# A change to a kernel

A Trainium2 kernel in raw Bass. Each change is traced through the code before it is run; then its result is given, and at the end why.

## The inputs

From the reference program:

~~~python
D_MODEL = 1024
BATCH = 1
SEQ = 1024
DEPTH = 2
DEC_BATCH = 8
DEC_SEQ = 1
PAST_LEN = 4096
PAGE_SIZE = 128
HEAD_DIM = 64
A_WIDTH = D_MODEL // 2
CONV_W = 3
B_HEADS = (D_MODEL // 2) // HEAD_DIM
B_KV_HEADS = 2
SWA_WINDOW = 128
C_WIDTH = D_MODEL // 2
POOL_WINDOWS = (2, 4, 8, 16)
POOL_GROUPS = len(POOL_WINDOWS)
POOL_GC = C_WIDTH // POOL_GROUPS
POOL_PAD = max(POOL_WINDOWS) - 1
D_HEADS = (D_MODEL // 2) // HEAD_DIM
DIL_PATTERNS = ((128, 1), (512, 4), (2048, 16))
DIL_MAX_WINDOW = max(w for w, _ in DIL_PATTERNS)
MEM_LEN = 256
CA_HEADS = 4
CA_HEAD_DIM = D_MODEL // CA_HEADS
FFN_HIDDEN = -(-8 * D_MODEL // (3 * 256)) * 256
N_EVEN = (DEPTH + 1) // 2
N_ODD = DEPTH // 2
EVEN_IN = 3 * A_WIDTH + (B_HEADS + 2 * B_KV_HEADS) * HEAD_DIM
EVEN_SPLITS = (A_WIDTH, 2 * A_WIDTH, 3 * A_WIDTH, 3 * A_WIDTH + B_HEADS * HEAD_DIM,
               3 * A_WIDTH + (B_HEADS + B_KV_HEADS) * HEAD_DIM)
EVEN_MIX = A_WIDTH + B_HEADS * HEAD_DIM
RMS_EPS = 1e-6
~~~

The reference program's inputs, by name, type and shape:

~~~text
x_prompt: float32 [1, 1024, 1024]
x_sample: float32 [8, 1, 1024]
mem_prompt: float32 [1, 256, 1024]
cache_conv: float32 [1, 8, 2, 512]
cache_swa_k: float32 [1, 8, 128, 2, 64]
cache_swa_v: float32 [1, 8, 128, 2, 64]
state_pool: float32 [1, 8, 15, 512]
cache_dil_k: float32 [1, 8, 2048, 8, 64]
cache_dil_v: float32 [1, 8, 2048, 8, 64]
cache_mem_k: float32 [2, 8, 256, 4, 256]
cache_mem_v: float32 [2, 8, 256, 4, 256]
norm_mix: float32 [2, 1024]
norm_ca: float32 [2, 1024]
norm_mem: float32 [2, 1024]
norm_ffn: float32 [2, 1024]
norm_final: float32 [1024]
w_in_even: float32 [1, 1024, 2304]
conv_w: float32 [1, 3, 512]
sinks: float32 [1, 8]
w_out_even: float32 [1, 1024, 1024]
w_in_odd: float32 [1, 1024, 2048]
pool_w: float32 [1, 4, 128, 128]
pool_scale: float32 [1, 512]
w_out_odd: float32 [1, 1024, 1024]
w_ca_q: float32 [2, 1024, 1024]
w_ca_kv: float32 [2, 1024, 2048]
w_ca_o: float32 [2, 1024, 1024]
w_ffn_in: float32 [2, 1024, 5632]
w_ffn_out: float32 [2, 2816, 1024]
~~~

## The kernel

This version passes the check below. Parts that the changes do not touch are left out, as marked.

~~~python
from contextlib import ExitStack
import numpy as np
import concourse.bass as bass
from concourse import mybir
F32 = mybir.dt.float32
F32R = mybir.dt.float32r
ALU = mybir.AluOpType
ACT = mybir.ActivationFunctionType
AX_X = mybir.AxisListType.X
P = 128
D = 1024
SEQ = 1024
# ... lines 13 to 22 left out
HEAD = 64
# ... lines 24 to 31 left out
QB = SEQ // P
# ... lines 33 to 35 left out
JOBS = {"swa": [(qb, (0, 1)) for qb in reversed(range(QB))],
        "mem": [(qb, (0,)) for qb in range(QB)]}
STRIDE = {"swa": 256, "mem": 256}
RING = {"swa": 3, "mem": 2}
BLOCK_ORDER = (0, 1, 2, 3, 4, 5, 6, 7)
CLASSES = 4
FAR = P // CLASSES
PIECES = [(qb, max(0, qb - 1), min(2, qb + 1), FAR * max(0, qb - 1)) for qb in BLOCK_ORDER]
SAMPLE_S = 5
SCORE_ORDER = list(range(SAMPLE_S)) + ["sample"] + list(range(SAMPLE_S, len(PIECES)))
HALVES = [2 if piece[3] else 1 for piece in PIECES] + [1]
P1_WIDTH = [max(P * piece[2] + piece[3] for piece in PIECES[slot::3]) for slot in range(3)]
def halves_until(k):
    return sum(HALVES[:len(PIECES) if k == "sample" else k])
def blocks_of(k, half):
    return range(-(-PIECES[k][3] // P) if half else PIECES[k][2])
def place_in_half(h, half, b):
    return 512 * half + 256 * h + P * b
def source_block(k, h, half, b):
    return P1_WIDTH[k % 3] * h + (0 if half else PIECES[k][3]) + P * b
BIAS_ORDER = SCORE_ORDER
# ... lines 57 to 128 left out
def job_events(n):
    return {e: n for e in ("scored", "peaked", "biased", "exped", "inverted", "normed", "turned", "turned_in",
                           "mixed", "mixed_out")} | {"drawn": 1, "redrawn": 1}
# ... lines 132 to 134 left out
def phases():
# ... lines 136 to 138 left out
    for l in range(2):
        out.append((f"norm_mix{l}", 1, 0, PER_NORM | ({} if l else {"mix_inverted": 3, "mix_spread": 3})))
        if l == 0:
            out.append(("kv0", 1, 2, {"v_turned": 1, "v_ready": 1}))
            out.append(("att0", PAIRS, 4, job_events(len(JOBS["swa"]) + 1)
                        | {"q_spread": 1, "sunk": len(JOBS["swa"]) + 1}))
        else:
            out.append(("pool1", 1, 4, {"delta_ready": 4, "pooled": 12, "pooled_out": 12}))
            out.append(("att1pre", 1, 1, {}))
            n = len(PIECES)
            for i in range(PAIRS):
# ... lines 150 to 156 stand in the diff
        out.append((f"norm_ca{l}", 1, 0, PER_NORM | MEM_NORM))
        out.append((f"crosspre{l}", 1, 1, {}))
        for h in range(CA_HEADS):
            out.append((f"cross{l}_{h}", 1, 6 if h < CA_HEADS - 1 else 5,
                        job_events(len(JOBS["mem"]) + 1) | {"q_spread": 1, "v_turned": 1, "v_ready": 1}))
        out.append((f"casplit{l}", 1, 0, {"hi_ready": 12, "lo_ready": 12}))
        out.append((f"caout{l}", 4, 2, {"squared": 6, "added": 6}))
        out.append((f"norm_ffn{l}", 1, 0, {"zeroed": 1, "summed": 1, "rooted": 1, "rsqrted": 3, "col_inverted": 1, "col_scaled": 1,
# ... lines 165 to 189 left out
CREDIT = {"unit_split": 2, "unit_started": 1, "freed_dve": 6, "peaked": 1, "exped": 1,
          "turned": 1, "mixed_out": 1, "added": 2}
N_UNITS = sum(turns * units for _, turns, units, _ in PHASES)
def at(event, phase, turn=0, k=0):
    base = CREDIT.get(event, 0)
    for name, turns, _, events in PHASES:
        per = events.get(event, 0)
        if name == phase:
            return turn * per + (base + k)
        base += turns * per
    raise KeyError(phase)
# ... lines 201 to 203 left out
def chunk_ready(source):
    def value(t, k):
# ... lines 206 to 210 left out
        return at("lo_ready", source, 0, pieces.index((t, k // 2)) + 1) if k % 2 == 0 else None
# ... lines 212 to 214 left out
def bank_wait(phase, turn, p):
# ... lines 216 to 218 left out
    bank = plan[p][0]
    before = [j for j in range(p - 1, -1, -1) if plan[j][0] == bank]
# ... lines 221 to 223 left out
    done = sum(w == who for _, w in plan[:j + 1])
    total = sum(w == who for _, w in plan)
# ... lines 226 to 266 left out
def key_blocks(kind, job):
    qb = JOBS[kind][job][0]
# ... lines 269 to 291 left out
def program(nc, dram):
    ctx = ExitStack()
    with ctx:
# ... lines 295 to 309 left out
        ident = place("ident", [P, P])
# ... lines 311 to 322 left out
        def over(*items, start=None):
            at_, out = start or region, []
# ... lines 325 to 353 left out
        bias1, inv1 = binv1[:, 0:4], binv1[:, 4:8]
# ... lines 355 to 417 left out
        lin3 = ctx.enter_context(nc.psum_tensor("linear", [P, 4 * 512], F32))
# ... lines 419 to 421 left out
        ps_o = lin3[:, 1536:2048]
# ... lines 423 to 437 left out
        sem = {n: ctx.enter_context(nc.semaphore(n)) for n in names}
# ... lines 439 to 496 left out
        def _(pool):
# ... lines 498 to 503 left out
            def high(out, src):
                pool.tensor_scalar(out, src, 1.0, 0.0, ALU.mult, ALU.add).then_inc(sem["hi_split"], 1)
# ... lines 506 to 594 left out
        def _(pe):
# ... lines 596 to 622 left out
            def begin(phase, t, chunks, hi, lo, slot, u=0):
# ... lines 624 to 626 left out
                if chunks[0] == 0:
# ... lines 628 to 630 left out
                    else:
                        pe.wait_ge(sem["peaked"], at("peaked", f"att1_{PAIRS - 1}", 0, len(PIECES) + 1))
# ... lines 633 to 658 left out
            def turn_values(phase, turn, k, v, n, new):
# ... lines 660 to 663 left out
                pe.transpose(ps_o[0:BATCH_S, 0:P], v[:, SEQ:TOK], ident[:]).then_inc(sem["v_turned"], 1)
            def attention_step(phase, turn, kind, q, k, vnat, vnew, qd, p, pt, ps, ks, vs, drawn, emptied, part=0, slots=None, turn_v=None):
# ... lines 666 to 668 left out
                def step(what, job):
                    s, t = jobs_before + order_s(kind, job), jobs_before + order_t(job, n)
                    if what == "S":
# ... lines 672 to 697 left out
                        else:
                            kb, nb = key_blocks(kind, job)
                            qb, heads = JOBS[kind][job]
# ... lines 701 to 709 left out
                    elif what == "T":
# ... lines 711 to 727 left out
                        mm.then_inc(sem["turned"], 1)
                    elif what == "R":
                        pe.wait_ge(sem["drawn"], at("drawn", phase, turn, part + 1))
# ... lines 731 to 734 left out
                    else:
                        if kind == "mem" and job == 0:
                            pe.wait_ge(sem["v_ready"], at("v_ready", phase, turn, part + 1))
                        pe.wait_ge(sem["turned_in"], at("turned_in", phase, turn, t + 1))
                        if job == n - 1:
                            pe.wait_ge(sem["drawn"], at("drawn", phase, turn, part + 1))
# ... lines 741 to 764 left out
                        else:
                            kb, nb = key_blocks(kind, job)
# ... lines 767 to 772 left out
                        mm.then_inc(sem["mixed"], 1)
# ... lines 774 to 807 left out
            def cross(l):
# ... lines 809 to 814 left out
                pe.matmul(ps_o[:, 0:MEM], ones[:], mem_sum[:], start=True, stop=True).then_inc(sem["mem_summed"], 1)
# ... lines 816 to 881 left out
            def ffn(l):
                def first_pair(ph, source):
                    norm = f"norm_ffn{l}"
                    def bank_free(b, t):
# ... lines 886 to 892 left out
                        elif b in (3, 6, 5):
                            pe.wait_ge(sem["freed_dve"], done + 2 * FIRST_READS.index({3: 1, 6: 0, 5: 3}[b]) + t + 1)
                    for b, part in FIRST_STEPS:
                        name = PRODUCTS[b]
                        if part == 0:
                            pe.wait_ge(sem["block_split"], at("block_split", ph, 0, FIRST_ORDER.index(b) + 1))
                        for t in range(2):
                            if part == 0:
                                bank_free(b, t)
                            for kp in (2 * part, 2 * part + 1):
                                if t == 0:
                                    pe.wait_ge(sem["combo_lo"], at("combo_lo", norm, 0, LO_ORDER.index((kp, name)) + 1))
# ... lines 905 to 924 left out
                def spread_roots(tiles):
                    pe.wait_ge(sem["freed_dve"], at("freed_dve", f"ffnpre{l}", 0, 2 * FIRST_READS.index(4) + 2))
# ... lines 927 to 959 left out
                def down_pair(g, u):
                    ph, y = f"ffndown{l}", y_split[g % 2]
                    for b, name in enumerate(PRODUCTS):
                        pe.wait_ge(sem["block_split"], at("block_split", ph, g, 7 * u + b + 1))
                        for m in range(2):
# ... lines 965 to 967 left out
                            for t in range(2):
                                tokens = slice(PART * t, PART * t + PART)
                                for kp in range(2):
                                    if u == 0 and m == 0 and t == 0:
                                        pe.wait_ge(sem["y_lo"], at("y_lo", ph, g, DOWN_SPLITS.index((name, kp)) + 1))
# ... lines 973 to 1004 left out
                def columns_of(t, squares, start=True, stop=True):
                    for j, o in enumerate(range(0, TILE, P)):
                        m = min(P, TILE - o)
                        mm = pe.matmul(final_columns[t][j][0:m, :], squares[:, o:o + m], ones[:, 0:1], start=start, stop=stop,
                                       skip_group_check=True)
# ... lines 1010 to 1059 left out
            def mix_columns(t):
# ... lines 1061 to 1066 left out
                for j, o in enumerate(range(a, b, P)):
                    m = min(P, b - o)
                    mm = pe.matmul(lin[5][0:m, 3 * j + t:3 * j + t + P], rs[:, o:o + m], ones[:], start=True, stop=True,
                                   skip_group_check=True)
# ... lines 1071 to 1153 left out
            def dilated(i):
# ... lines 1155 to 1157 left out
                def score(k):
                    pe.wait_ge(sem["peaked"], at("peaked", ph, 0, SCORE_ORDER.index(k)))
                    if k == "sample":
# ... lines 1161 to 1165 left out
                        for j, (o, w, a) in enumerate(todo):
                            mm = pe.matmul(o, w, a, start=(j < 4), stop=(j >= len(todo) - 4), skip_group_check=True)
                    else:
                        qb, kb, nb, far = PIECES[k]
                        pe.wait_ge(sem["freed_dve"], at("freed_dve", ph, 0, 3 if i == PAIRS - 1 else 4 if k == 0 else 6))
                        for of, start, end, step_ in (("far", 0, far * CLASSES, CLASSES), ("near", P * kb, P * kb + P * nb, 1)):
                            for h in range(2):
                                for r in range(CLASSES if end > start else 0):
                                    rows, first = slice(HEAD * h, HEAD * h + HEAD), start + (r if of == "far" else 0)
                                    to = 512 * h + (0 if of == "far" else far)
                                    mm = pe.matmul(ps_s[FAR * r:FAR * r + FAR, to:to + (end - start) // step_],
                                                   q1_of[i][rows, P * qb + r:P * qb + P:CLASSES], keys1[i][rows, first:end:step_],
                                                   start=True, stop=True, skip_group_check=True)
                    mm.then_inc(sem["scored"], 1)
                def turn(k):
                    pe.wait_ge(sem["exped"], at("exped", ph, 0, SCORE_ORDER.index(k) + 1))
                    done = halves_until(k)
                    if k == 0 and i < PAIRS - 1:
                        pe.wait_ge(sem["v_ready"], at("v_ready", ph, 0, 1))
                    if k == 0 and i == PAIRS - 1:
                        pe.wait_ge(sem["mixed_out"], at("mixed_out", ph))
                    if k == "sample":
                        pe.wait_ge(sem["normed"], at("normed", ph, 0, 1))
                        pe.wait_ge(sem["turned_in"], at("turned_in", ph, 0, done))
# ... lines 1190 to 1195 stand in the diff
                        for h in range(2):
                            for b in blocks_of(k, half):
# ... lines 1198 to 1208 stand in the diff
                        todo = [(to(b), pt1[:, row(m, b):row(m, b) + 32], vs[:, b, m, :]) for m in range(3) for b in range(BATCH_S)]
                        todo += [(to(b), pt1[0:BATCH_S, row(3, b):row(3, b) + 32], vnew1[:, :]) for b in range(BATCH_S)]
                        for j, (o, w, a) in enumerate(todo):
                            mm = pe.matmul(o, w, a, start=(j < 4), stop=(j >= len(todo) - 4), skip_group_check=True)
                        mm.then_inc(sem["mixed"], 1)
                        return
# ... lines 1215 to 1242 stand in the diff
                        score(k)
                    elif what == "T":
                        turn(k)
                    elif what == "V":
                        mix(k)
                    else:
                        pe.wait_ge(sem["drawn"], at("drawn", ph, 0, 1))
                        for b in range(2):
                            mm = pe.transpose(ps_t[:, P * b:P * b + P], drawn1[:, P * b:P * b + P], ident[:])
# ... lines 1252 to 1254 left out
            for i in range(PAIRS):
# ... lines 1256 to 1288 left out
                else:
                    pe.wait_ge(sem["turned_in"], at("turned_in", ph, 0, HALVES[0]))
# ... lines 1291 to 1310 left out
        def _(act):
            def past_waits():
                act.sem_inc(gate_sem["act"], 1)
            def copy(out, in_, **kw):
                return act.activation(out, in_, ACT.Copy, **kw)
# ... lines 1316 to 1323 left out
            def follow(source, turn, k, n, a, b, sq=None, banks=sq_banks):
# ... lines 1325 to 1332 left out
                if hi is not None:
                    copy(flat(hi[:, n, a:b]), flat(xs), scale=gain).then_inc(sem["hi_ready"], 1)
# ... lines 1335 to 1338 left out
            def high_piece(mix, hi, t, q):
                c, (a, b) = slice(2 * q, 2 * q + 2), TILES[t]
                copy(hi[:, c, a:b], mix[:, c, a:b]).then_inc(sem["hi_ready"], 1)
# ... lines 1342 to 1349 left out
            def values_in(vnat, vnew, phase, turn, k):
                act.wait_ge(sem["v_turned"], at("v_turned", phase, turn, k + 1))
                copy(vnat[:, :, :], ps_t[:, 0:1024].rearrange("p (b d) -> p b d", b=QB))
                copy(vnew[:, :], ps_o[0:BATCH_S, 0:P]).then_inc(sem["v_ready"], 1)
            def attention(phase, turn, kind, mix, chunk, p, pt, ps, drawn, part=0, values=None, store=None, ahead={}, redrawn=True):
                n = len(JOBS[kind])
                before = part * (n + 1)
                scale = 1.0 / 16.0 if kind == "mem" else 1.0 / 8.0
                nkb = {"swa": 1, "mem": 2}[kind]
                wide = 512 if kind == "mem" else 256
                for g, group in enumerate(groups(kind, emptying=True)):
                    if store and g == len(JOBS[kind]):
                        store()
                    for what, job in group:
# ... lines 1364 to 1369 left out
                        if what == "S":
                            act.wait_ge(sem["biased"], at("biased", phase, turn, s + 1))
                            if kind == "mem" and job != "sample" and job >= 2:
                                act.wait_ge(sem["turned"], at("turned", phase, turn, before + job - 1))
                            heads = (0,) if job == "sample" else JOBS[kind][job][1]
                            m = P
                            for u, h in enumerate(heads):
# ... lines 1377 to 1379 left out
                                else:
                                    at_ = STRIDE[kind] * u
# ... lines 1382 to 1393 left out
                        elif what == "T":
                            act.wait_ge(sem["turned"], at("turned", phase, turn, t + 1))
# ... lines 1396 to 1401 left out
                            mm.then_inc(sem["turned_in"], 1)
# ... lines 1403 to 1416 left out
                        elif job == "sample":
                            act.wait_ge(sem["mixed"], at("mixed", phase, turn, t + 1))
                            past_waits()
                            copy(drawn[:, 0:wide], ps_o[:, 0:wide]).then_inc(sem["drawn"], 1)
                        else:
                            act.wait_ge(sem["mixed"], at("mixed", phase, turn, t + 1))
# ... lines 1423 to 1426 left out
                            else:
                                qb, heads = JOBS[kind][job]
# ... lines 1429 to 1432 left out
            def cross(l):
# ... lines 1434 to 1441 left out
                for h in range(CA_HEADS):
# ... lines 1443 to 1449 left out
                    def values_turned():
# ... lines 1451 to 1454 left out
                        copy(vnatc[:, :, :], ps_t[:, 512:1024].rearrange("p (m d) -> p m d", m=2)).then_inc(sem["v_ready"], 1)
# ... lines 1456 to 1471 left out
                def high(kp, *names):
                    for name in names:
                        copy(combination("hi", kp, name), combination("val", kp, name)).then_inc(sem["combo_hi"], 1)
# ... lines 1475 to 1513 left out
                copy(combination("hi", 3, "T1"), hid_val[:, 1, 0:HALF]).then_inc(sem["combo_hi"], 1)
# ... lines 1515 to 1530 left out
            def first_roots(l, ahead):
# ... lines 1532 to 1534 left out
                for t, (a, b) in enumerate(TILES):
                    act.wait_ge(sem["spread_out"], at("spread_out", ph, 0, t + 1))
                    copy(rs[:, a:b], ffn_spread_banks[t][:, 0:TILE]).then_inc(sem["rsqrted"], 1)
            a11, a12, a21, a22 = (w_raw[:, s, 512 * k:512 * k + 512] for s in range(2) for k in range(2))
            block_of = (a11, w_sum[:, 1, :], a12, a21, w_sum[:, 0, :], a22, w_sum[:, 1, :])
            def first_copy(l):
                ph = f"ffnpre{l}"
                for t in range(2):
# ... lines 1543 to 1545 left out
                    copy(gate[:, 1, PART * t:PART * t + PART], lin[FIRST_BANKS[0][t]][:, 0:PART]).then_inc(sem["freed_dve"], 1)
            def first_cast(l, b):
# ... lines 1548 to 1555 left out
                copy(w_hi[:, place_ // 2, 512 * (place_ % 2):512 * (place_ % 2) + 512], block_of[b]).then_inc(sem["hi_cast"], 1)
            def ffn(l):
# ... lines 1558 to 1571 left out
                def hid_high(n):
                    c, half = quarters[n]
                    copy(hid_hi[:, c, half], hid_last[:, c, half]).then_inc(sem["hid_hi"], 1)
# ... lines 1575 to 1581 left out
                def high(g, k):
# ... lines 1583 to 1586 left out
                    copy(y_split[g % 2][:, kp, 0, n, :], y_val[g % 2][:, kp, 1, n, :]).then_inc(sem["y_hi"], 1)
# ... lines 1588 to 1624 left out
                def cast(b, ph, i, m, raw, later=0):
# ... lines 1626 to 1634 left out
                    copy(w_hi[:, b % 4 // 2, 512 * (b % 2):512 * (b % 2) + 512], block).then_inc(sem["hi_cast"], 1)
# ... lines 1636 to 1715 left out
                def gain_of(n):
                    last = slice(*TILES[2])
                    copy(answer[:, n, last], x[:, n, last], scale=gains[:, GAINS.index("final"), n:n + 1]).then_inc(sem["last_gained"], 1)
# ... lines 1719 to 1752 left out
            def high_parts(t):
                a, b = TILES[t]
                for n in range(CH):
# ... lines 1756 to 1759 left out
                    copy(h_hi[:, n, a:b], x[:, n, a:b], scale=gains[:, GAINS.index("mix0"), n:n + 1]).then_inc(sem["hi_ready"], 1)
# ... lines 1761 to 1772 left out
            def mix_rows(t):
                act.wait_ge(sem["mix_spread"], at("mix_spread", "norm_mix0", 0, t + 1))
                copy(rs[:, slice(*TILES[t])], lin[(4, 5, 4)[t]][:, 0:TILE]).then_inc(sem["rsqrted"], 1)
            high_parts(0)
            act.dma_start(x[:, :, TILE * 2:TOK], dram["x"][:, :, TILE * 2:TOK]).then_inc(loads["x2"], 16)
            act.dma_start(ident[:], dram["ident"]).then_inc(loads["consts"], 16)
# ... lines 1779 to 1815 left out
            def out_and_memory(l, mix):
# ... lines 1817 to 1824 left out
                g = GAINS.index(f"mem{l}")
# ... lines 1826 to 1828 left out
                for i in range(4):
                    follow_turn(f"out{l}", i)
                    if i < 2:
# ... lines 1832 to 1835 left out
                        for c in range(4 * i, 4 * i + 4):
                            mm = copy(mem_hi[:, c, :], mem_raw[:, c, :], scale=gains[:, g, c:c + 1])
# ... lines 1838 to 1841 left out
                act.activation(mem_rs[:], ps_o[:, 0:MEM], ACT.Sqrt, bias=eps[:, 0:1], scale=1.0 / D).then_inc(sem["mem_rooted"], 1)
# ... lines 1843 to 1849 left out
            def pool_out(g):
                for t, (a, b) in enumerate(TILES):
                    act.wait_ge(sem["pooled"], at("pooled", "pool1", 0, 3 * g + t + 1))
                    copy(mix1[:, g, a:b], sum_banks[t][:, 0:TILE], scale=pool_gain[:, g:g + 1]
# ... lines 1854 to 1863 left out
            def dilated(i):
                ph = f"att1_{i}"
                def exponential(k):
                    act.wait_ge(sem["biased"], at("biased", ph, 0, BIAS_ORDER.index(k) + 1))
                    if k == "sample":
                        act.activation(ps1[:, :], ps1[:, :], ACT.Exp, scale=1.0 / 8.0, bias=bias[:, 0:1], accum_out=den[:, 0:1]
                                       ).then_inc(sem["exped"], 1)
                        load_slot(i, "dil_v", "v_slot")
                        return
                    _, _, nb, far = PIECES[k]
                    if k >= 2:
                        act.wait_ge(sem["inverted"], at("inverted", ph, 0, BIAS_ORDER.index(k - 2) + 1))
                    for h in range(2):
                        piece = p1[k % 3][:, P1_WIDTH[k % 3] * h:P1_WIDTH[k % 3] * h + far + P * nb]
                        c, d = 2 * (k % 2) + h, 4 * (k % 2) + h
# ... lines 1879 to 1891 stand in the diff
                        act.wait_ge(sem["tile_done"], at("tile_done", ph, 0, 6))
                        high_piece(mix1, h_hi, *SOONER[n])
                    if what == "S":
                        if SCORE_ORDER.index(k):
                            exponential(SCORE_ORDER[SCORE_ORDER.index(k) - 1])
                        if k == (4 if i == PAIRS - 1 else 1):
                            act.wait_ge(values_out, 16 * i + 16)
                            if i:
                                act.wait_ge(sem["mixed"], at("mixed", ph))
                            act.dma_start(vfar1[:, :, :], v_scratch.rearrange("(s j r) d -> j s (r d)", s=2, r=CLASSES)
                                          ).then_inc(loads["vfar"], 16)
                        if k == 5 and i < PAIRS - 1:
                            act.wait_ge(sem["freed_dve"], at("freed_dve", ph, 0, 9))
                            act.dma_start(dram["dil_k_out" if i + 1 == PAIRS - 1 else "dil_v_out"][i + 1], v1[:, :]).then_inc(stored["v"], 16)
                    elif what == "T":
                        done = halves_until(k)
                        if k == "sample":
                            act.wait_ge(sem["mixed"], at("mixed", ph, 0, done))
# ... lines 1910 to 1915 stand in the diff
                            act.wait_ge(sem["mixed"], at("mixed", ph, 0, done + half - 1 if k and HALVES[k - 1] > 1 else done))
                            c = slice(512 * half, 512 * half + 512)
                            out, in_ = (t[:, c].rearrange("p (u n) -> p u n", u=2) for t in (pt1, ps_t))
                            w, rest = P * len(blocks_of(k, half)), PIECES[k][3] % P if half else 0
                            full = w - P if rest else w
                            if full:
                                mm = copy(out[:, :, 0:full], in_[:, :, 0:full])
                            if rest:
                                mm = copy(out[:, :, full:w], in_[:, :, full:w], scale=rows1[:, rest // FAR - 1:rest // FAR])
# ... lines 1925 to 1931 stand in the diff
                        if i < PAIRS - 1:
                            load_slot(i + 1, "dil_k", "k_slot")
                    elif what == "R":
                        act.wait_ge(sem["redrawn"], at("redrawn", ph, 0, 1))
                        for h in range(2):
                            r = HEAD * h
                            mm = copy(mix1[r:r + HEAD, 4 + i, SEQ:TOK].rearrange("p (c n) -> p c n", c=2),
                                      ps_t[r:r + HEAD, h:h + 272].rearrange("p (c n) -> p c n", c=2)[:, :, 0:136:34])
                        mm.then_inc(sem["mixed_out"], 1)
# ... lines 1941 to 1946 left out
            for i in range(PAIRS):
# ... lines 1948 to 1954 left out
                values_in(vnat1, vnew1, ph, 0, 0)
                act.wait_ge(sem["v_ready"], at("v_ready", ph, 0, 1))
                act.wait_ge(loads["vfar"], 16 * i)
                act.dma_start(v_scratch.rearrange("(b p) d -> p b d", b=QB), vnat1[:, :, :]).then_inc(values_out, 16)
# ... lines 1959 to 1972 left out
            out_and_memory(1, mix1)
# ... lines 1974 to 1980 left out
        def _(dve):
# ... lines 1982 to 1996 left out
            def low_part(source, turn, k, n, a, b):
# ... lines 1998 to 2000 left out
                dve.scalar_tensor_tensor(flat(lo[:, n, a:b]), flat(x[:, n, a:b]), gains[:, g, n],
                                         flat(hi[:, n, a:b]).bitcast(F32), ALU.mult, ALU.subtract).then_inc(sem["lo_ready"], 1)
# ... lines 2003 to 2016 left out
            def empty(phase, turn, p, out, factor, w=TILE):
                dve.wait_ge(sem["tile_done"], at("tile_done", phase, turn, p + 1))
                dve.tensor_tensor(out, lin[tile_plan(phase)[p][0]][:, 0:w], factor, ALU.mult).then_inc(sem["freed_dve"], 1)
# ... lines 2020 to 2034 left out
            def attention_ops(phase, turn, kind, p, ps, mask, smask, part=0):
                n = len(JOBS[kind])
                before = part * (n + 1)
                scale = 1.0 / 16.0 if kind == "mem" else 1.0 / 8.0
# ... lines 2039 to 2044 left out
                def bias_of(job):
# ... lines 2046 to 2052 left out
                    else:
                        dve.wait_ge(sem["turned"], at("turned", phase, turn, before + (0 if job == "sample" else max(0, job - RING[kind] + 1))))
# ... lines 2055 to 2068 left out
                    dve.tensor_scalar(bias[0:m, c], peak[0:m, c], -scale, None, ALU.mult).then_inc(sem["biased"], 1)
                def normalise(job):
# ... lines 2071 to 2080 left out
                    dve.reciprocal(inv[0:m, c], total[0:m, c]).then_inc(sem["inverted"], 1)
                    dve.wait_ge(sem["inverted"], at("inverted", phase, turn, s + 1))
# ... lines 2083 to 2100 left out
            def spread(q, qd, ph, turn, part, at_freed):
# ... lines 2102 to 2105 left out
                dve.tensor_copy(cols[HEAD:P, 1:2 * P:34], q[HEAD:P, SEQ:TOK]).then_inc(sem["q_spread"], 1)
# ... lines 2107 to 2154 left out
            def combine(l):
# ... lines 2156 to 2161 left out
                def value(kp, name, of, out=None):
                    c, half = 2 * kp + int(of[1]) - 1, slice(HALF * (int(of[2]) - 1), HALF * int(of[2]))
                    count[0] += 1
                    dve.scalar_tensor_tensor(combination("val", kp, name) if out is None else out, x[:, c, half], gains[:, g, c:c + 1], rs_ca[:, half],
                                             ALU.mult, ALU.mult).then_inc(sem["t_made"], 1)
# ... lines 2167 to 2192 left out
                def weight_low(b):
                    place_ = FIRST_SLOT[b]
                    out, hi = (w[:, place_ // 2, 512 * (place_ % 2):512 * (place_ % 2) + 512] for w in (w_lo, w_hi))
                    dve.wait_ge(sem["hi_cast"], at("hi_cast", pre, 0, FIRST_CASTS.index(b) + 1))
# ... lines 2197 to 2321 left out
                def scaled(n, roots_, product):
                    c, half = FIRST_QUARTERS[n]
                    dve.wait_ge(sem["rsqrted"], at("rsqrted", ph, 0, roots_))
                    dve.wait_ge(sem["freed_dve"], at("freed_dve", f"ffnpre{l}", 0, 2 * FIRST_READS.index(product) + 2))
                    dve.tensor_tensor(gate[:, c, half], gate[:, c, half], rs[:, half], ALU.mult).then_inc(sem["gate_ready"], 1)
# ... lines 2327 to 2366 left out
            def gate_read(ph, i, p, b):
                read_pair(ph, i, p, b, (gate[:, 1, FIRST], gate[:, 0, SECOND], gate[:, 1, SECOND]), rs[:, FIRST], gate[:, 0, FIRST])
                if b >= 4:
                    c, half = QUARTERS[b - 3]
                    dve.wait_ge(sem["freed_dve"], at("freed_dve", ph, i, p + 2 * b + 2))
                    dve.tensor_tensor(gate[:, c, half], gate[:, c, half], rs[:, half], ALU.mult).then_inc(sem["gate_ready"], 1)
            def first_read(l, b):
# ... lines 2374 to 2377 left out
                for t in range(2):
                    tokens = slice(PART * t, PART * t + PART)
                    bank = lin[FIRST_BANKS[b][t]][:, 0:PART]
                    def read_before(product):
                        dve.wait_ge(sem["freed_dve"], at("freed_dve", ph, 0, 2 * FIRST_READS.index(product) + t + 1))
                    dve.wait_ge(sem["tile_done"], at("tile_done", ph, 0, 2 * FIRST_ORDER.index(b) + t + 1))
# ... lines 2384 to 2395 left out
            def up_read(ph, i, b, stores):
# ... lines 2397 to 2402 left out
                if b >= 4:
                    c, half = QUARTERS[b - 3]
                    dve.wait_ge(sem["freed_dve"], at("freed_dve", ph, i, 2 * b + 2))
                    dve.tensor_tensor(hid_out[:, c, half], hid_val[:, c, half], gate[:, c, half], ALU.mult).then_inc(sem["hid_done"], 1)
            def join(name, one, two, op):
                dve.tensor_tensor(hid_joined[:, T_SLOT[name], :], one, two, op).then_inc(sem["joined"], 1)
            def regate(ph, i, n, order=QUARTERS):
                c, half = order[n]
                dve.wait_ge(sem["gated"], at("gated", ph, i, n + 1))
                dve.tensor_tensor(gate[:, c, half], gate[:, c, half], rs[:, half], ALU.mult).then_inc(sem["regated"], 1)
# ... lines 2413 to 2417 left out
            def ffn(l):
                b11, b12, b21, b22 = (hid_out[:, c, half] for c in range(2) for half in (FIRST, SECOND))
                made = lambda name: hid_joined[:, T_SLOT[name], :]
                def late_regate(ph, i, b):
                    c, half = QUARTERS[b + 2]
                    dve.wait_ge(sem["gated"], at("gated", ph, i))
                    dve.tensor_tensor(gate[:, c, half], gate[:, c, half], rs[:, half], ALU.mult).then_inc(sem["regated"], 1)
# ... lines 2425 to 2601 left out
            def first_turn(i):
# ... lines 2603 to 2606 left out
                dve.tensor_scalar(sink8[:], cur[:, 19:22], 8.0, None, ALU.mult).then_inc(dve_step, 1)
# ... lines 2608 to 2615 left out
                for position in range(2 * FILL_TILES + 1):
# ... lines 2617 to 2619 left out
                    if position == 14:
# ... lines 2621 to 2623 left out
                        dve.tensor_tensor(conv_t[:, :], conv_t[:, :], rs[:, :], ALU.mult).then_inc(dve_step, 1)
# ... lines 2625 to 2642 left out
                    if position == 12:
                        dve.wait_ge(sem["freed_dve"], at("freed_dve", "att0", i, 9))
                        dve.tensor_scalar(conv_t[:, 0:SEQ], conv_u[:, 0:SEQ], cur[:, 0:1], None, ALU.mult)
                        dve.tensor_scalar(conv_t[:, SEQ:TOK], past(0), cur[:, 0:1], None, ALU.mult).then_inc(dve_step, 1)
# ... lines 2647 to 2696 left out
            for g, w in enumerate(POOL_WINDOWS):
# ... lines 2698 to 2720 left out
                dve.scalar_tensor_tensor(d[:, 16:SEQ], win[:, 16:SEQ], 1.0 / w, u[:, 16:SEQ], ALU.mult, ALU.subtract)
                chained(dve.tensor_tensor(head, win[:, 0:16], pool_rcp[:, g, :], ALU.mult))
# ... lines 2723 to 2725 left out
                dve.scalar_tensor_tensor(d[:, SEQ:TOK], pool_s[:, 1, :], 1.0 / w, u[:, SEQ:TOK], ALU.mult, ALU.subtract
# ... lines 2727 to 2735 left out
            def dilated(i):
                ph = f"att1_{i}"
                def peaks(k):
                    n = SCORE_ORDER.index(k)
                    dve.wait_ge(sem["scored"], at("scored", ph, 0, n + 1))
                    past_waits()
                    if k == "sample":
# ... lines 2743 to 2745 left out
                        dve.tensor_scalar(bias[:, 0:1], peak[:, 0:1], -1.0 / 8.0, None, ALU.mult).then_inc(sem["biased"], 1)
                        return
                    _, _, nb, far = PIECES[k]
                    w = far + P * nb
                    dve.wait_ge(sem["turned"], at("turned", ph, 0, halves_until(max(0, k - 2))))
                    c = 4 * (k % 2)
                    for h in range(2):
                        at_ = P1_WIDTH[k % 3] * h
                        op = dve.tensor_tensor_reduce(p1[k % 3][:, at_:at_ + w], ps_s[:, 512 * h:512 * h + w], mask1[:, 448 - w:448],
                                                      1.0, NEG, ALU.add, ALU.max, peak1[:, c + h:c + h + 1])
                    op.then_inc(sem["peaked"], 1)
                    if k >= 2:
                        dve.wait_ge(sem["exped"], at("exped", ph, 0, SCORE_ORDER.index(k - 2) + 1))
                    dve.wait_ge(sem["peaked"], at("peaked", ph, 0, n + 1))
                    dve.tensor_scalar(bias1[:, 2 * (k % 2):2 * (k % 2) + 2], peak1[:, c:c + 2], -1.0 / 8.0, None, ALU.mult
                                      ).then_inc(sem["biased"], 1)
                def invert(k):
                    dve.wait_ge(sem["exped"], at("exped", ph, 0, SCORE_ORDER.index(k) + 1))
                    n = BIAS_ORDER.index(k)
                    if k == "sample":
                        dve.reciprocal(inv[:, 0:1], den[:, 0:1]).then_inc(sem["inverted"], 1)
                        dve.wait_ge(sem["inverted"], at("inverted", ph, 0, n + 1))
                        dve.tensor_scalar(sel["dil"][:], token_mask[:], ps1[:, 384:385], inv[:, 0:1], ALU.mult, ALU.mult)
                        dve.tensor_scalar(ps1[:, 0:384], ps1[:, 0:384], inv[:, 0:1], None, ALU.mult).then_inc(sem["normed"], 1)
# ... lines 2770 to 2783 stand in the diff
                        for n in LAST_SPLITS.get(k, ()) if i == PAIRS - 1 else ():
                            past_waits()
                            split("split1", mix1, h_hi, h_lo, SOONER[n:n + 1], n)
# ... lines 2787 to 2793 stand in the diff
            last = None
            for i in range(PAIRS):
                ph = f"att1_{i}"
                step = dilated(i)
                def woven(table, position, do):
                    for what, k in table.get(position, ()) if do else ():
                        do(what, k)
                woven(DIL_DRAIN, 0, last)
# ... lines 2802 to 2807 left out
                spread(q1_of[i], qd1, ph, 0, 0, at("freed_dve", ph, 0, 3))
# ... lines 2809 to 2837 left out
            out_and_memory(1, mix1)
# ... lines 2839 to 2844 left out
def unit_list(i):
# ... lines 2846 to 2853 left out
    pair_cols = [np.r_[HEAD * c:HEAD * c + HEAD, HEAD * (4 + c):HEAD * (4 + c) + HEAD] for c in range(PAIRS)]
# ... lines 2855 to 2894 left out
def masks():
# ... lines 2896 to 2907 left out
    far = CLASSES * ((QB - 1) * FAR + query[:, None] // CLASSES - np.arange((QB - 2) * FAR)[None, :])
    both = dilated(np.concatenate([far, near], axis=1)).astype(np.float32)
# ... lines 2910 to 2979 left out
~~~

## The check

Each version is built for the chip and then run in the instruction-level simulator with its race detector on. The run must end, and the outputs must be finite and agree with the reference within bounds. A version can fail by a data race, a semaphore race, a deadlock, NaN or inf, wrong values, a read of memory that it has not written, or a refusal by the build. The simulator fills memory that was never written with NaN and refuses most reads of bytes that still belong to an earlier tile.

## Change 1, to the kernel above

~~~diff
--- before.py
+++ after.py
@@ -150,7 +150,7 @@
                 out.append((f"att1_{i}", 1, 3 if i < PAIRS - 1 else 2,
                             {"q_spread": 1, "v_turned": 1, "v_ready": 1, "scored": n + 1, "peaked": n + 1,
                              "biased": len(BIAS_ORDER), "exped": n + 1, "inverted": QB + 1, "normed": 1,
-                             "turned": sum(HALVES), "turned_in": sum(HALVES), "mixed": sum(HALVES), "spread": QB, "fanned": QB, "laid": QB, "scaled": QB, "drawn": 1,
+                             "turned": sum(HALVES), "turned_in": sum(HALVES), "mixed": sum(HALVES), "weighed": QB, "righted": QB, "placed": QB, "drawn": 1,
                              "redrawn": 1, "mixed_out": 1}))
         out.append((f"split{l}", 1, 0, {"hi_ready": 12, "lo_ready": 12}))
         out.append((f"out{l}", 4, 2, tiles(6)))
@@ -1190,6 +1190,7 @@
                         for b in range(3):
                             pe.transpose(ps_t[:, P * b:P * b + P], ps1[:, P * b:P * b + P], ident[:])
                         pe.transpose(ps_t[0:BATCH_S, 384:512], sel["dil"][:], ident[:]).then_inc(sem["turned"], 1)
+                        right(QB - 1)
                         return
                     for half in range(HALVES[k]):
                         pe.wait_ge(sem["turned_in"], at("turned_in", ph, 0, done + half - 1 if k and HALVES[k - 1] > 1 else done))
@@ -1198,11 +1199,18 @@
                                 to, at_ = place_in_half(h, half, b), source_block(k, h, half, b)
                                 mm = pe.transpose(ps_t[:, to:to + P], p1[k % 3][:, at_:at_ + P], ident[:])
                         mm.then_inc(sem["turned"], 1)
+                    if k:
+                        right(k - 1)
+                def right(k):
+                    pe.wait_ge(sem["weighed"], at("weighed", ph, 0, k + 1))
+                    pe.wait_ge(sem["placed"], at("placed", ph, 0, k))
+                    c = P * (k % 2)
+                    pe.transpose(ps_o[:, P:2 * P], drawn1[:, c:c + P], ident[:]).then_inc(sem["righted"], 1)
                 def mix(k):
                     done = halves_until(k)
                     if k == "sample":
                         pe.wait_ge(sem["turned_in"], at("turned_in", ph, 0, done + 1))
-                        pe.wait_ge(sem["scaled"], at("scaled", ph, 0, QB))
+                        pe.wait_ge(sem["placed"], at("placed", ph, 0, QB))
                         pe.wait_ge(loads["v_slot"], 16 * (5 + i))
                         row = lambda m, b: P * m + 32 * (b % 4)
                         to = lambda b: ps_o[32 * (b % 4):32 * (b % 4) + 32, P * (b // 4):P * (b // 4) + P]
@@ -1215,28 +1223,27 @@
                     qb, kb, nb, far = PIECES[k]
                     if k == 0 and i == PAIRS - 1:
                         pe.wait_ge(sem["v_ready"], at("v_ready", ph, 0, 1))
-                    pe.wait_ge(sem["scaled"], at("scaled", ph, 0, k))
+                    pe.wait_ge(sem["weighed"], at("weighed", ph, 0, k))
                     pe.wait_ge(sem["turned_in"], at("turned_in", ph, 0, done + 1))
                     for m in blocks_of(k, 0):
                         for h in range(2):
-                            r, at_ = HEAD * h, place_in_half(h, 0, m)
-                            mm = pe.matmul(ps_o[r:r + HEAD, 0:P], vnat1[:, kb + m, r:r + HEAD], pt1[:, at_:at_ + P],
-                                           start=(m == 0), stop=(m == nb - 1 and not far), skip_group_check=True)
+                            for c in range(CLASSES):
+                                at_ = place_in_half(h, 0, m) + FAR * c
+                                mm = pe.matmul(ps_o[FAR * c:FAR * c + FAR, HEAD * h:HEAD * h + HEAD], pt1[:, at_:at_ + FAR],
+                                               vnat1[:, kb + m, HEAD * h:HEAD * h + HEAD], start=(m == 0 and h == 0),
+                                               stop=(m == nb - 1 and not far), skip_group_check=True)
                     mm.then_inc(sem["mixed"], 1)
                     if far:
                         pe.wait_ge(loads["vfar"], 16 * i + 16)
                         pe.wait_ge(sem["turned_in"], at("turned_in", ph, 0, done + 2))
                         for b in blocks_of(k, 1):
-                            for c in range(CLASSES):
-                                for h in range(2):
-                                    r, at_ = HEAD * h, place_in_half(h, 1, b) + FAR * c
-                                    mm = pe.matmul(ps_o[r:r + HEAD, FAR * c:FAR * c + FAR], vfar1[:, b, P * c + r:P * c + r + HEAD],
-                                                   pt1[:, at_:at_ + FAR], start=False, stop=(b == blocks_of(k, 1)[-1]),
-                                                   skip_group_check=True)
+                            for h in range(2):
+                                for c in range(CLASSES):
+                                    at_, from_ = place_in_half(h, 1, b) + FAR * c, P * c + HEAD * h
+                                    mm = pe.matmul(ps_o[FAR * c:FAR * c + FAR, HEAD * h:HEAD * h + HEAD], pt1[:, at_:at_ + FAR],
+                                                   vfar1[:, b, from_:from_ + HEAD], start=False,
+                                                   stop=(b == blocks_of(k, 1)[-1]), skip_group_check=True)
                         mm.then_inc(sem["mixed"], 1)
-                    pe.wait_ge(sem["fanned"], at("fanned", ph, 0, k + 1))
-                    c = P * (k % 2)
-                    pe.transpose(ps_o[:, P:2 * P], drawn1[:, c:c + P], ident[:]).then_inc(sem["spread"], 1)
                 def step(what, k):
                     past_waits()
                     if what == "S":
@@ -1879,13 +1886,11 @@
                         mm = act.activation(piece, piece, ACT.Exp, scale=1.0 / 8.0, bias=bias1[:, c:c + 1],
                                             accum_out=den1[:, d:d + 1])
                     mm.then_inc(sem["exped"], 1)
-                def fan(k):
-                    act.wait_ge(sem["inverted"], at("inverted", ph, 0, BIAS_ORDER.index(k) + 1))
-                    if k >= 2:
-                        act.wait_ge(sem["spread"], at("spread", ph, 0, k - 1))
-                    c = 2 * (k % 2)
-                    copy(drawn1[:, P * (k % 2):P * (k % 2) + P].rearrange("p (h n) -> p h n", h=2),
-                         inv1[:, c:c + 2].rearrange("p (h n) -> p h n", n=1).to_broadcast([P, 2, HEAD])).then_inc(sem["fanned"], 1)
+                def lay(k):
+                    act.wait_ge(sem["righted"], at("righted", ph, 0, k + 1))
+                    qb = PIECES[k][0]
+                    copy(mix1[:, 4 + i, P * qb:P * qb + P].rearrange("p (a r) -> p r a", r=CLASSES),
+                         ps_o[:, P:2 * P].rearrange("p (r a) -> p r a", r=CLASSES)).then_inc(sem["placed"], 1)
                 def step(what, k):
                     past_waits()
                     for n in LAST_SPLITS.get(k, ()) if i == PAIRS - 1 and what == "S" else ():
@@ -1910,6 +1915,7 @@
                             act.wait_ge(sem["turned"], at("turned", ph, 0, done + 1))
                             copy(pt1[:, 0:384], ps_t[:, 0:384])
                             copy(pt1[0:BATCH_S, 384:512], ps_t[0:BATCH_S, 384:512]).then_inc(sem["turned_in"], 1)
+                            lay(QB - 1)
                             return
                         for half in range(HALVES[k]):
                             act.wait_ge(sem["turned"], at("turned", ph, 0, done + half + 1))
@@ -1925,7 +1931,8 @@
                             mm.then_inc(sem["turned_in"], 1)
                         if k == 6:
                             exponential(SCORE_ORDER[-1])
-                        fan(k)
+                        if k:
+                            lay(k - 1)
                     elif what == "V" and k == "sample":
                         act.wait_ge(sem["mixed"], at("mixed", ph, 0, sum(HALVES)))
                         copy(drawn1[:, 0:256], ps_o[:, 0:256]).then_inc(sem["drawn"], 1)
@@ -2770,14 +2777,16 @@
                         return
                     c = 4 * (k % 2)
                     dve.reciprocal(inv1[:, 2 * (k % 2):2 * (k % 2) + 2], den1[:, c:c + 2]).then_inc(sem["inverted"], 1)
-                def scale(k):
-                    qb = PIECES[k][0]
-                    dve.wait_ge(sem["spread"], at("spread", ph, 0, k + 1))
-                    out = mix1[:, 4 + i, P * qb:P * qb + P].rearrange("p (a r) -> p r a", r=CLASSES)
-                    by_class = lambda ap: ap.rearrange("p (r a) -> p r a", r=CLASSES)
-                    dve.tensor_copy(out, by_class(ps_o[:, P:2 * P])).then_inc(sem["laid"], 1)
-                    dve.wait_ge(sem["laid"], at("laid", ph, 0, k + 1))
-                    dve.tensor_tensor(out, by_class(ps_o[:, 0:P]), out, ALU.mult).then_inc(sem["scaled"], 1)
+                def weigh(k):
+                    dve.wait_ge(sem["mixed"], at("mixed", ph, 0, halves_until(k) + HALVES[k]))
+                    if k >= 2:
+                        dve.wait_ge(sem["righted"], at("righted", ph, 0, k - 1))
+                    by_head = lambda ap: ap.rearrange("p (h n) -> p h n", h=2)
+                    c = 2 * (k % 2)
+                    dve.wait_ge(sem["inverted"], at("inverted", ph, 0, BIAS_ORDER.index(k) + 1))
+                    dve.tensor_tensor(by_head(drawn1[:, P * (k % 2):P * (k % 2) + P]), by_head(ps_o[:, 0:P]),
+                                      inv1[:, c:c + 2].rearrange("p (h n) -> p h n", n=1).to_broadcast([P, 2, HEAD]), ALU.mult
+                                      ).then_inc(sem["weighed"], 1)
                 def step(what, k):
                     if what == "S":
                         peaks(k)
@@ -2787,7 +2796,7 @@
                     elif what == "T" and k != "sample":
                         invert(k)
                     elif what == "V" and k != "sample":
-                        scale(k)
+                        weigh(k)
                     if (what, k) == ("S", 6):
                         invert("sample")
                 return step
~~~

### Trace

1. The hunks, in order.
- Event table: `spread`, `fanned`, `laid`, `scaled` give way to `weighed`, `righted`, `placed`, each QB = 8 per phase.
- PE `turn("sample")`: adds `right(7)`.
- PE `turn(k)`: adds `right(k - 1)` for k ≥ 1. New `right(k)` transposes `drawn1[:, c:c + P]` into `ps_o[:, P:2 * P]`.
- PE `mix("sample")`: waits `placed` 8 in place of `scaled` 8.
- PE `mix(k)`: waits `weighed` k. Operands are swapped, `pt1` stationary, output `ps_o[32c:32c+32, 64h:64h+64]`, `start=(m == 0 and h == 0)`. The closing transpose and its `fanned` wait are removed.
- ACT: `fan` becomes `lay(k)`, a copy from `ps_o[:, 128:256]` to `mix1[:, 4 + i, ...]`, called after T of k+1 and of the sample.
- DVE: `scale` becomes `weigh(k)`, which reads `ps_o[:, 0:P]` and `inv1` and writes `drawn1`.

2. Semaphore names. `sem` is built from `names`, whose lines are left out, so it cannot be seen whether the three new names are created. None of them is in `CREDIT`; the base is the sum over earlier phases, 8i.

3. Legality. FAR = 128/4 = 32. Near matmul: lhsT `pt1[:, at_:at_ + FAR]` is [128, 32], rhs `vnat1[:, kb + m, 64h:64h+64]` is [128, 64], output [32, 64] from partition 0, 32, 64 or 96. The Trainium skill, TensorE: Matmul & The Clock Gate, allows column tiles at these four starts, taken from the output's start partition. `weigh` has one PSUM input and one SBUF input, both [128, 2, 64], and all operands start at partition 0. `lay` is an ACT read of PSUM with equal shapes [128, 4, 32]. The operands are legal.

4. Written-bits. `ps_o = lin3[:, 1536:2048]` is 512 fp32 columns, one bank. The Trainium skill, PSUM — Partial Sum Buffer, states that a first matmul clears the bits of the whole bank on the quadrants it writes, and that a later matmul overwrites where the bit is clear and adds where it is set. Run k = 1 (nb = 2, far = 0):
- m=0, h=0, c=0..3: start, clears quadrant c, writes columns 0:64.
- m=0, h=1: no start, columns 64:128 clear, overwrite.
- m=1, both heads: bits set, add.
For k = 7 (far = 192, `blocks_of(7, 1)` = 0, 1) the far matmuls add on the same cells. Could `right` clear bits inside a group? It sits in `turn`, whereas both halves of a group sit inside one `mix` call, so no transpose is issued between them. The sums are sound.

5. Values. `pt1` columns are queries in class order (partition 32r + a of `ps_s`), rows are keys. The new output has queries on partitions and (h, d) on columns. `inv1[:, c + h]` is per query partition in the same order, broadcast over d. The far operand index `P * c + HEAD * h` equals the old `P * c + r`. The transpose gives [(h d), (r a)], and `lay` writes it through the old `(a r) -> r a` view. The layout matches.

6. Progress. HALVES = [1,1,2,2,2,2,2,2,1]; `halves_until` gives 0,1,2,4,...,12 and 14 for the sample. `weigh(0)` waits `mixed` 1, `weigh(2)` waits 4, `weigh(7)` waits 14, matching the increments of `mix`. `right(k-1)` in T(k) needs `weighed` k, hence `mix(k-1)` issued earlier on PE. The existing ACT wait `mixed >= done + half - 1` or `done` before copying into `pt1` already needs it: `mix(k-1)` precedes the second half of T(k), which waits on `turned_in` of the first. For T(1), ACT waits `mixed` 1, which allows T(1) ahead of V(0) in principle; the step order table is left out. A deadlock is not shown by the printed lines.

7. The bank in steady state. Accesses to `ps_o`: PE `mix(k)` writes 0:128, DVE `weigh(k)` reads 0:128, PE `right(k)` writes 128:256, ACT `lay(k)` reads 128:256.
- `mix(k)` → `weigh(k)`: `mixed`. `weigh(k)` → `right(k)`: `weighed` k+1. `right(k)` → `lay(k)`: `righted` k+1.
- `weigh(k-1)` → `mix(k)`: `weighed` k. `lay(k-1)` → `right(k)`: `placed` k.
- What orders `lay(k-1)` against `mix(k)`? PE runs `right(k-1)` at the end of T(k) and then `mix(k)`. The waits in `mix(k)` are `weighed` k, `turned_in` done+1, `vfar`, `turned_in` done+2. On ACT, `turned_in` is incremented by the `pt1` copies, and `lay(k - 1)` comes after them in the T step. Neither `turned_in` value covers `lay(k-1)`.

8. Numbers for step 7, phase i = 0. k = 1: PE finishes `right(0)`, `righted` = 1. `mix(1)` waits `weighed` 1, already met by `right(0)`, and `turned_in` 2. ACT increments `turned_in` to 2 and its next instruction in the step is `lay(0)`, whose wait `righted` 1 is met at about that time. PE then writes `ps_o[:, 0:128]` with 16 matmuls while ACT reads `ps_o[:, 128:256]`: same bank, all four quadrants. k = 4: `turned_in` 7 and 8 release `mix(4)`, and `lay(3)` follows the copy that makes 8, alongside the far matmuls. k = 7 is the same with 13, 14 and `lay(6)`, with `exponential` only at k = 6 in between. Could another PE wait between T(k) and V(k) cover it? `placed` is waited on only in `right` (value k-1 at that point, covering `lay(k-2)`) and in `mix("sample")`. Should T(k+1) come first, its `right(k)` would need `weighed` k+1, hence `mix(k)`, so `mix(k)` must precede it. A `score` in between waits on `peaked` from DVE, and a piece's also on `freed_dve`, not on ACT's `lay`. The same PSUM page states that any two engines on one bank and quadrant collide, disjoint columns included. This pair is unordered.

9. A second pair. `weigh(k)` on DVE against `lay(k-1)` on ACT: `weigh(k)` waits `mixed`, `righted` k-1 and `inverted`, none of which follows `lay(k-1)`. Read against read on one bank also collides. In the old code DVE did both reads and `mix(k)` waited `scaled` k, which covered the whole bank; that cover went with `scale`.

10. `drawn1`. `weigh(k)` writes slot k % 2, last read by `right(k-2)`; `righted` k-1 closes it. The sample's copy into `drawn1[:, 0:256]` waits `mixed` 15, behind `placed` 8 and so behind `right(7)`. Across phases, `weigh(0)` waits on `mix(0)` of the new phase against the previous phase's R transposes of `drawn1`; the weaving (`DIL_DRAIN`) is left out.

11. Sample. `mix("sample")` writes `ps_o[:, 0:256]` after `placed` 8, so after `lay(7)`, `right(7)` and `weigh(7)`. That end of the phase is ordered.

12. `inv1` and `mix1`. `weigh` waits `inverted` for its own reciprocal. `invert(k+2)` rewrites the slot behind `weigh(k+1)`, whose `mixed` wait covers `weigh(k)` because `mix(k+1)` waited for `weighed` k+1. `mix1` chunk 4+i is now written by ACT, and `high_piece` and `split` read `mix1` in the last phase; `SOONER` and `split` are left out, so this is not decided.

13. Weighing. The build should accept the operands, the accumulation and layout are right, and no cycle of waits is shown. The missing order between `lay(k-1)` and `mix(k)` on the `ps_o` bank exists on every schedule and is first met at k = 1 of `att1_0`; the `weigh`/`lay` pair follows. The forecast is a PSUM bank conflict reported as a data race.

Verdict before the run: it fails with a data race (chance of passing: 17 in 100).

### Result

The version failed with a data race.

~~~text
PsumBankConflict: PSUM bank conflict (core 0): PE WRITE(linear) and the earlier Activation READ(linear) both use PSUM bank 3, partitions 0-31, and nothing orders them: the earlier instruction is Activation instruction #1061 and engine PE is only synchronized with Activation instructions through #1060.
Prior Instruction I-19056 : ACT Activation wait:S[righted]>=1 out=[dt.float32@mix1_92_set+4128:[[8256, 128], [1, 4], [4, 32]]] in=[dt.float32@linear_set+1664:[[2048, 128], [1, 128]], 0, 1, 0] func=ActivationFunctionType.Copy  update:S[placed]++1
Current Instruction I-8405 :  PE Matmult wait:S[turned_in]>=74 out=[dt.float32@linear_set+1536:[[2048, 32], [1, 64]]] in=[dt.float32@vnat1_96_set:[[1024, 128], [1, 64]], dt.float32@pt1_102_set:[[1024, 128], [1, 32]]] start_tensor_calc=True stop_tensor_calc=False tile_size=(128, 32) tile_position=(0, 0) 
~~~

## Trying a fix

Steps 7 and 8 found it: the ACT read waiting `righted>=1` is `lay(0)`, and the PE write waiting `turned_in>=74` is `mix(1)`, on PSUM bank 3. `mix(k)` must wait for `placed` k; that also orders step 9's `weigh(k)` through `mixed`.

~~~diff
--- before.py
+++ after.py
@@ -1224,5 +1224,5 @@
                     if k == 0 and i == PAIRS - 1:
                         pe.wait_ge(sem["v_ready"], at("v_ready", ph, 0, 1))
-                    pe.wait_ge(sem["weighed"], at("weighed", ph, 0, k))
+                    pe.wait_ge(sem["placed"], at("placed", ph, 0, k))
                     pe.wait_ge(sem["turned_in"], at("turned_in", ph, 0, done + 1))
                     for m in blocks_of(k, 0):
~~~

`placed` k follows `lay(k-1)`, hence `right(k-1)` and `weigh(k-1)`, so no bank cover is lost. `lay(k-1)` needs only `right(k-1)` from T(k), issued before V(k), so no cycle is expected. At k = 6 `exponential(7)` comes first, as it did before `fan(6)`. The remaining risks are a later T step placed ahead of the V step that `right` needs, and unseen readers of `mix1`, now written by ACT. Chance of passing: 77 in 100.

The patched version passed the check.

The run confirms that `placed` k closes the fault and that no deadlock or race remains in the simulator; the patched version was not run on a chip. "`lay(k-1)` needs only `right(k-1)` from T(k)" is too narrow: ACT reaches it behind the `pt1` copies, which wait for `turned` and `mixed`. The patch cures the fault and keeps the change. It gives up overlap of `mix(k)` with `lay(k-1)`, which the bank forbids.

## Why change 1 failed

The rule is in the message and in the Trainium skill, PSUM — Partial Sum Buffer: two engines on one bank and quadrant must be ordered even at disjoint columns. That page says an overlap on the chip raises a collision error and mostly gives the reader wrong data; whether these two overlap in time there is not run.

Before the change DVE made both reads of the bank in `scale`, and `mix(k)` waited `scaled` k.

The trace in hindsight. The forecast was right. Steps 7 and 8 decided it.

Step 6 is false in "the second half of T(k), which waits on `turned_in` of the first": for half 1 the wait is at most `done`, which covers piece k-1; the first half of k would be `done + 1`. Its sentence that the ACT wait "already needs it" is false too: that wait needs `mix(k-1)` (for the first half of k ≥ 3 only its near matmuls) to have completed before ACT copies, but it does not put V(k-1) ahead of T(k) on PE. Only `right(k-1)`, new in T(k), needs that order. The step order is left out, and that the patched version ended shows that it holds.

Steps 2, 6, 10 and 12 rested on left-out lines. The run shows that the new semaphores exist. The patched version, one wait apart, settles in the simulator the doubts on deadlock, `drawn1` across phases and the `mix1` readers, and bears out steps 4 and 5. Step 9's pair was not reported, as the run failed earlier; no run tested it alone.

To carry over. When a PSUM read moves to another engine, list every engine that touches that bank and check that each later access by another engine to the same bank and quadrant, matmul or read, is ordered after that read, directly or through a chain of waits. Disjoint columns of one bank and quadrant give no cover.
